# A change to a kernel

A Trainium2 kernel in raw Bass. Each change is traced through the code before it is run; then its result is given, and at the end why.

## The inputs

From the reference program:

~~~python
D_MODEL = 1024
BATCH = 1
SEQ = 1024
DEPTH = 2
N_MIXERS = 2
N_LRU_LAYERS = (DEPTH + N_MIXERS - 1) // N_MIXERS
N_RWKV_LAYERS = DEPTH // N_MIXERS
D_RNN = 1280
LRU_BLOCKS = 10
LRU_BLOCK = D_RNN // LRU_BLOCKS
CONV_WIDTH = 4
LRU_C = 8.0
LRU_MIN_RAD = 0.9
LRU_MAX_RAD = 0.999
RW_HEAD = 64
RW_HEADS = D_MODEL // RW_HEAD
LORA_DECAY = 64
LORA_AAA = 64
LORA_MV = 32
LORA_GATE = 160
N_SHIFT_MIX = 6
RW_GN_EPS = 64e-5
D_FF = ((8 * D_MODEL // 3 + 255) // 256) * 256
D_PLE = 256
RMS_EPS = 1e-6
_first_inputs = first_inputs
_narrow_inputs = first_inputs
DEPTH_2 = 1
CONV_WIDTH_2 = D_MODEL
CONV_SIZE = 31
SSM_WIDTH = D_MODEL // 2
SSM_GROUP = 16
SSM_GROUPS = SSM_WIDTH // SSM_GROUP
SSM_STATE = 64
DT_MIN = 0.001
DT_MAX = 0.1
LN_EPS = 1e-5
IN_SPLITS = (2 * CONV_WIDTH_2, CONV_WIDTH_2, SSM_WIDTH, SSM_WIDTH, D_MODEL, D_MODEL)
IN_WIDTH = sum(IN_SPLITS)
IN_OFFSETS = [int(v) for v in np.cumsum(IN_SPLITS)[:-1]]
_drawn_inputs = setup_inputs
def setup_inputs(seed=0):
    out = dict(first_inputs(seed))
    for name, value in second_inputs(seed + 1).items():
        if name != "x":
            out[name + "_2"] = value
    return out
def setup_inputs(seed=0):
    import zlib
    import numpy as np
    out = dict(_drawn_inputs(seed))
    spreads = {}
    factors = {'conv_b_2': 5.302,
     'conv_ln_gain_2': 3.648,
     'conv_ln_bias_2': 8.0,
     'ssm_lambda_re_2': 64.0,
     'ssm_lambda_im_2': 40.872,
     'ssm_log_dt_2': 44.208,
     'ssm_b_re_2': 57.296,
     'ssm_b_im_2': 58.672,
     'ssm_c_re_2': 58.928,
     'ssm_c_im_2': 56.64,
     'b_ssm_glu_2': 61.1,
     'post_norm_gain_2': 3.592}
    for name, (base, spread) in spreads.items():
        noise = np.random.default_rng([zlib.crc32(name.encode()), seed]).standard_normal(out[name].shape)
        drawn = base * np.exp(spread * noise) if base else spread * noise
        out[name] = jnp.asarray(drawn.astype(out[name].dtype))
    for name, factor in factors.items():
        out[name] = (out[name] * factor).astype(out[name].dtype)
    return out
~~~

## The kernel

This version passes the check below. Parts that the changes do not touch are left out, as marked.

~~~python
import numpy as np
import concourse.bass as bass
from concourse import mybir
from contextlib import ExitStack
P = 128
T = 1024
HALF = 512
D = 1024
DT = D // P
RNN = 1280
RT = RNN // P
FF = 2816
# ... lines 13 to 20 left out
CHUNK = 64
# ... lines 22 to 49 left out
    def passed(self, n):
        self.base += n
# ... lines 52 to 58 left out
def build(nc, A, out, stop=None, start=None):
# ... lines 60 to 63 left out
    with ctx:
# ... lines 65 to 125 left out
        def after(name, n):
            s = sig(name)
            return s.sem, s.at(n)
        def tick(name, by=1):
            return sig(name).sem, by
        def passed(counts):
            for name, n in counts.items():
                sig(name).passed(n)
# ... lines 134 to 144 left out
        class Flow:
# ... lines 146 to 192 left out
            def hi(self, act, upto):
                while self.next_hi <= min(upto, len(self.strips) - 1):
# ... lines 195 to 200 left out
                    act.activation(self.slot(whi, n), self.raw[n], ACT.Copy).then_inc(*tick("w_hi"))
# ... lines 202 to 212 left out
            def half(self, turn, h):
                return ps[self.bank_of[turn]][:, h, :]
# ... lines 215 to 218 left out
            def out(self, turn):
                return tick(f"ps_out_{self.bank_of[turn]}")
            def enter(self, pe, turn):
                if self.nth[turn] > 0:
                    pe.wait_ge(*self.free(turn))
# ... lines 224 to 249 left out
            def passed(self):
                n, j = len(self.strips), len(self.loads)
                passed({"w_in_0": 16 * ((j + 1) // 2), "w_in_1": 16 * (j // 2), "w_hi": n, "w_lo": n, "w_mm": n})
                passed({f"ps_out_{a}": n for a, n in enumerate(self.uses)})
# ... lines 254 to 311 left out
        class Fast:
# ... lines 313 to 330 left out
            def load(self, sp, q, k):
# ... lines 332 to 336 left out
                src = self.source[q][k // 2][:, :, (k % 2) * half * P:(k % 2 + 1) * half * P]
                sp.dma_start(self.block(2 + k, half), src.rearrange("m p n -> p m n")).then_inc(*tick(f"q_in_{k}", 16))
# ... lines 339 to 402 left out
            def passed(self):
                n = len(self.units)
                passed({f"q_in_{k}": 16 * n for k in range(4)})
                passed({"q_sum": 4 * n, "q_x": n, "q_p": n, "q_u": n, "q_c22": 2 * n, "q_7a": n})
        class FastOperand:
# ... lines 408 to 426 left out
            def high(self, act, i, j):
                act.wait_ge(*{0: after("n_raw", j + 1), 1: after("n_raw", 2 * j + 5), 4: after("n_raw", 2 * j + 6),
                              2: after("n_t", j + 1), 3: after("n_t", 2 * j + 6)}[i])
                act.activation(self.hx[i][:, j, :], self.lr[i][:, j, :], ACT.Copy).then_inc(*tick("n_hi"))
            def high_whole(self, act, i):
                act.wait_ge(*after("n_t", 16 if i == 6 else 20))
                act.activation(self.hx[i][:, :, :], self.lr[i][:, :, :], ACT.Copy).then_inc(*tick("n_hi"))
# ... lines 434 to 496 left out
            def passed(self):
                passed({"n_sq": DT, "n_sum": DT - 1, "n_raw": 12, "n_t": 20, "n_hi": 22, "n_lo": 12, "n_late": 4,
                        "n_norm": 1, "n_rms": 1})
        class LateOperand(FastOperand):
# ... lines 501 to 506 left out
            def high(self, act, i, j):
                act.wait_ge(*{0: after("n_raw", j + 1), 1: after("n_raw", j + 5), 2: after("n_t", j + 1)}[i])
                act.activation(self.hx[i][:, j, :], self.lr[i][:, j, :], ACT.Copy).then_inc(*tick("n_hi"))
            def high_whole(self, act, i):
                act.wait_ge(*(after("n_raw", 12) if i == 4 else after("n_t", {5: 8, 3: 12, 6: 16}[i])))
                act.activation(self.hx[i][:, :, :], self.lr[i][:, :, :], ACT.Copy).then_inc(*tick("n_hi"))
# ... lines 513 to 543 left out
            def passed(self):
                passed({"n_sq": DT, "n_sum": DT - 1, "n_raw": 12, "n_t": 16, "n_hi": 16, "n_lo": 12, "n_late": 4,
                        "n_norm": 1, "n_rms": 1})
        HX = dram("ffn_x", [len(FAST_GROUPS), 7, P, 4, HALF])
        class FastFeed:
# ... lines 549 to 584 left out
            def emit(self, block, tail, ahead=3):
# ... lines 586 to 651 left out
                def _(act):
# ... lines 653 to 664 left out
                    def high(v, i):
                        act.wait_ge(*after(f"x7_in_{i}", 16 * v))
                        act.activation(part(hx, v, i), part(lr, v, i), ACT.Copy).then_inc(*tick("x7_hi"))
# ... lines 668 to 724 left out
                    act.activation(ph, p, ACT.Copy).then_inc(*tick("p_hi"))
# ... lines 726 to 873 left out
            def passed(self):
                n, out = self.inner, self.count - self.inner
                passed({"p_in": 16, "p_hi": 1, "p_lo": 1, "gate_act": DT, "ple_done": DT, "q_g": 2 * n, "q_silu": 2 * n,
                        "q_v": n, "q_h": 2 * n, "q_t": 4 * n, "hx_g": 32 * n, "hx_e": 16 * n, "hx_s": 16 * n,
                        "q_c11": out, "q_efree": out, "q_sfree": out, "x7_hi": 21, "x7_lo": 21})
                passed({f"x7_in_{i}": 48 for i in range(7)})
# ... lines 880 to 906 left out
            def passed(self):
                passed({"tail_sq": DT, "tail_sum": DT - 1, "tail_mean": 1, "tail_r": 1})
        R_, G_ = (dram(f"rwd_{n}", [DT, P, T]) for n in "rg")
        PAIRS = T // (2 * CHUNK)
# ... lines 911 to 923 left out
        class SsmPrepare:
# ... lines 925 to 986 left out
            def states_out_of(self, act, c):
# ... lines 988 to 991 left out
                act.activation(self.two[:, :, :].rearrange("p z n -> p (z n)"), W.flat(turn), ACT.Copy).then_inc(*W.out(turn))
# ... lines 993 to 1158 left out
            def passed(self):
                passed({"sp_in": 48, "sp_dt": 1, "sp_angle": 1, "sp_mag": 1, "sp_sin": 2, "sp_chain": self.chain.n, "sp_rot": 1})
                passed({n: SU for n in ("sp_va", "sp_bt_mm", "sp_cq", "sp_gd_mm", "sp_gd")})
                passed({n: 16 * SU for n in ("sp_bt_out", "sp_cq_out", "sp_rot_out", "sp_gd_out")})
                passed({"h_kept": 16 * DT})
# ... lines 1164 to 1188 left out
        class TimeMixIn:
# ... lines 1190 to 1250 left out
            def emit(self, block, last_read):
# ... lines 1252 to 1274 left out
                def _(sp):
# ... lines 1276 to 1285 left out
                    def store(m):
# ... lines 1287 to 1289 left out
                        for i, (name, j) in enumerate((("ks", 0), ("aa", 2), ("rr", 1), ("ab", 3))):
                            sp.wait_ge(*after("op_q", 4 * m + i + 1))
                            if m >= DT - 2:
                                sp.dma_start(scan.ops[:, m, j, :], L[name](z)[:, 0:2 * CHUNK]).then_inc(*tick("scan_in_b", 16))
# ... lines 1294 to 1296 left out
                    def scan_first():
                        sp.wait_ge(*after("w_mm", at["k", DT - 1] + 1))
                        for t, name in ((scan.mask, "scan_mask"), (scan.level, "scan_level"), (scan.first, "scan_first")):
                            sp.dma_start(t[:, :, :], A[name]).then_inc(*tick("sc_const", 16))
                        sp.dma_start(scan.eye[:, :], A["scan_ident"]).then_inc(*tick("sc_const", 16))
# ... lines 1302 to 1308 left out
                        sp.dma_start(scan.ops[:, DT - 2:DT, 4, :], QD[0, :, DT - 2:DT, 4, :]).then_inc(*tick("scan_in_b", 16))
# ... lines 1310 to 1388 left out
                def _(act):
                    def x_high(z, k, src):
                        act.wait_ge(*x_free(z, k))
                        act.activation(xh[:, k, :], src, ACT.Copy).then_inc(*tick("tm_hi"))
# ... lines 1393 to 1409 left out
                    def moved(j):
# ... lines 1411 to 1414 left out
                        act.activation(qt[:, LEAD1:LEAD1 + T], W.flat(W.turn_of[n]), ACT.Copy).then_inc(*W.out(W.turn_of[n]))
                        W.hi(act, n + 3)
                    def hidden(j):
# ... lines 1418 to 1424 left out
                        act.activation(hid[j][0], p, ACT.Copy).then_inc(*tick("lora_hi"))
                    def put(key, turn, dst):
# ... lines 1427 to 1429 left out
                        act.wait_ge(*after("w_mm", at[key] + 1))
                        act.activation(stage[j % 3], W.flat(turn), ACT.Copy).then_inc(*W.out(turn))
                        act.wait_ge(*W.freed(turn))
                        act.dma_start(dst, in_pairs(stage[j % 3])).then_inc(*tick(f"tm_out_{j % 3}", 16))
                    def put_gate(j):
# ... lines 1435 to 1438 left out
                        act.activation(g_stage[:, j % 3, :], W.flat(turn), ACT.Copy).then_inc(*W.out(turn))
                        act.wait_ge(*W.freed(turn))
                        act.dma_start(in_pairs(G_[j, :, :]), in_pairs(g_stage[:, j % 3, :])).then_inc(*tick(f"tm_g_out_{j % 3}", 16))
                    def key_out(m):
# ... lines 1443 to 1450 left out
                        act.activation(L["ks"](z), W.flat(turn), ACT.Copy).then_inc(*W.out(turn))
# ... lines 1452 to 1468 left out
                    def powers(m):
# ... lines 1470 to 1473 left out
                        act.activation(pex[:, z, :, 1:1 + CHUNK], by_chunk(L["ss"](z)), ACT.Exp, scale=-DECAY).then_inc(*tick("op_p"))
                        act.wait_ge(*after("op_p", m + 1))
                        act.activation(L["ss"](z), L["ss"](z), ACT.Exp, scale=DECAY).then_inc(*tick("op_pi"))
                        act.activation(pc[:, m, :], pex[:, z, :, CHUNK], ACT.Copy).then_inc(*tick("op_pc"))
# ... lines 1478 to 1544 left out
                def _(dve):
                    def low(z, k, src):
                        dve.wait_ge(*after("tm_hi", DT * z + k + 1))
                        dve.tensor_tensor(xl[:, k, :], src, xh[:, k, :].bitcast(fp32), ALU.subtract).then_inc(*tick("tm_lo"))
# ... lines 1549 to 1604 left out
                    def finish(m):
# ... lines 1606 to 1618 left out
                        dve.tensor_tensor(by_chunk(rr), by_chunk(rr), pex[:, z, :, 1:1 + CHUNK], ALU.mult).then_inc(*tick("op_q"))
# ... lines 1620 to 1655 left out
                    dve.memset(reset[:, 0:T:CHUNK], 0.0).then_inc(*tick("op_consts"))
# ... lines 1657 to 1667 left out
            def passed(self):
                n = len(self.stored)
                passed({f"tm_out_{s}": 16 * ((n - s + 2) // 3) for s in range(3)})
                passed({"tm_x": DT, "tm_hi": 4 * DT, "tm_lo": 4 * DT, "mx_t": 3 * DT, "mx_x": 3 * DT, "x_free": 3 * (DT - 1),
                        "lora_act": 3, "lora_hi": 3, "lora_lo": 3, "w_scaled": 6, "tm_lead": 1, "op_consts": 3, "mu1": 2,
                        "op_q": 4 * DT, "g_mm": 6})
                passed({n: DT for n in ("sa_mm", "op_sq", "op_ab", "op_s", "op_p", "op_pi", "op_pc", "op_k2", "op_rk", "op_n2", "op_rksum",
                                        "op_log", "op_root", "op_kk", "op_b")})
                passed({f"op_{n}_in_{z}": 16 * DT // 2 for n in "rv" for z in range(2)})
                passed({f"tm_g_out_{s}": 16 * ((DT - s + 2) // 3) for s in range(3)})
                passed({f"op_out_{n}_{z}": 16 * DT // 2 for n in ("rr", "ks", "aa", "ab", "vv") for z in range(2)})
        @stage
        def first_layer():
            PART = (5, 5)
            with ExitStack() as c:
# ... lines 1683 to 1690 left out
                raw = at("hawk_y", [P, RT - 1, T], fp32, 72)
# ... lines 1692 to 1759 left out
                with nc.Block() as block:
# ... lines 1761 to 1824 left out
                    def _(act):
# ... lines 1826 to 1838 left out
                        def y_high(n):
# ... lines 1840 to 1842 left out
                            act.activation(ys[n][0], raw_y[n], ACT.Copy).then_inc(*tick("y_hi"))
# ... lines 1844 to 2059 left out
        def rwkv_scan(QD, pc, o, room):
            NC = T // CHUNK
            PAIRS = NC // 2
            LEVELS = 5
            RING = 4
            smask, slevel, sfirst, seye, ops, rt = room.mask, room.level, room.first, room.eye, room.ops, room.rt
            G, BK, UV, XX, Gx, NT, Wt = room.G, room.BK, room.UV, room.XX, room.Gx, room.NT, room.Wt
            AV, WA, S, grown, ys = room.AV, room.WA, room.S, room.grown, room.ys
            bank = [ps[b // 2][:, b % 2, :] for b in range(8)]
# ... lines 2069 to 2074 stand in the diff
                return t.unsqueeze(1).to_broadcast([P, DT, CHUNK])
            turn, incs = {}, []
            def claim(key, by=1):
                turn[key] = len(incs)
                incs.append(by)
            def claim_score(n):
                for h in range(2):
                    for e in range(2):
# ... lines 2083 to 2094 stand in the diff
                claim(("ys", n))
# ... lines 2096 to 2105 stand in the diff
                    for n in (n0, n0 + 1):
                        claim(("U", n), 2)
                        claim_state(n)
# ... lines 2109 to 2121 stand in the diff
                return sum(incs[t % RING:t:RING])
            def enter(pe, key):
                t = turn[key]
                if t >= RING:
                    pe.wait_ge(*after(f"ring_{t % RING}", used(t)))
            def out(key):
                return tick(f"ring_{turn[key] % RING}")
# ... lines 2129 to 2134 stand in the diff
                @block.sync
                def _(sp):
                    def load(p):
                        for h in range(2):
                            sp.wait_ge(*(after("pe_time", 4 * p) if h == 0 else after("pe_W", order(2 * p - 1, 0) + 1)))
                            sp.dma_start(ops[:, 4 * h:4 * h + 4, :, :].rearrange("p m j t -> p (m j t)"),
                                         QD[p, :, 4 * h:4 * h + 4, :, :].rearrange("p m j t -> p (m j t)"))\
                              .then_inc(*tick(f"ops_in_{h}", 16))
                    def load_rt(p):
                        if p >= 1:
                            sp.wait_ge(*after("pe_y", 2 * p))
# ... lines 2146 to 2148 left out
                    for p in range(PAIRS):
                        if p + 1 < PAIRS:
# ... lines 2151 to 2157 left out
                def _(pe):
                    def score(n):
                        x = ops[:, :, :, (n % 2) * CHUNK:(n % 2 + 1) * CHUNK]
                        for h in range(2):
# ... lines 2162 to 2165 left out
                            for e in range(2):
                                enter(pe, ("score", n, h, e))
                            for m in range(4 * h, 4 * h + 4):
                                for z, src in enumerate((BT, KT)):
                                    for e in range(2):
                                        r = half(e if z == 0 else 1 - e)
                                        mm = pe.matmul(four[place(("score", n, h, e))][r, m - 4 * h, :].rearrange("p (j t) -> p j t", j=2),
                                                       x[half(e), m, src, :], x[half(e), m, AT:RTS + 1, :],
                                                       start=True, stop=True)
                            mm.then_inc(*tick("pe_score"))
                    def raw(n):
                        x = ops[:, :, :, (n % 2) * CHUNK:(n % 2 + 1) * CHUNK]
                        for e in range(2):
                            enter(pe, ("raw", n, e))
                        for m in range(DT):
                            for z, (w, y) in enumerate(((BT, AT), (AT, BT))):
                                for e in range(2):
                                    r = half(e if z == 0 else 1 - e)
# ... lines 2184 to 2208 stand in the diff
                        else:
                            pe.wait_ge(*after("sc_XX", 2 * order(n, l - 1) + 2))
                        pe.wait_ge(*after("sc_NT", order(n, l) + 1))
                    def w_tile(n, l, m):
                        a = n % 2
                        for e in range(2):
                            mm = pe.matmul(eight[2 * a][half(e), m, :], NT[half(1 - e), a, (5 * (n // 2) + l) % 3, m, :],
# ... lines 2216 to 2222 left out
                    def w_beside_u(n, l, k):
# ... lines 2224 to 2230 left out
                        u.then_inc(*tick("pe_U"))
                    def x_step(n, l):
                        a = n % 2
                        pe.wait_ge(*after("sc_W", order(n, l) + 1))
                        for m in range(DT):
                            for e in range(2):
                                x, w = XX[half(e), n % 4, e, m, :], Wt[half(e), a, m, :]
                                mm = pe.matmul(eight[2 * a + e][half(e), m, :], w, x, start=True, stop=True)
                                if l < LEVELS - 1:
                                    mm = pe.matmul(eight[2 * a + e][half(1 - e), m, :], x, w, start=True, stop=True)
                        mm.then_inc(*tick("pe_XX"))
# ... lines 2242 to 2248 stand in the diff
                        for m in range(DT):
                            for e in range(2):
                                pe.matmul(eight[place(("WA", n))][half(e), m, :], UV[half(e), n % 4, e, m, :],
                                          XX[half(e), n % 4, e, m, :], start=True, stop=True)
                            for e in range(2):
                                mm = pe.matmul(eight[place(("AV", n))][half(e), m, :], G[half(1 - e), n % 4, e, m, 0:CHUNK],
                                               UV[half(1 - e), n % 4, e, m, :], start=True, stop=True)
                        mm.then_inc(*tick("pe_last"))
                    def u_ready(n):
                        pe.wait_ge(*gone(("AV", n)))
                        pe.wait_ge(*after("sc_S", n + 1))
                        enter(pe, ("U", n))
                    def u_tile(n, m):
                        a = n % 2
                        for e in range(2):
                            pe.matmul(eight[place(("U", n))][half(e), m, :], XX[half(e), n % 4, e, m, :], AV[half(e), a, m, :],
                                      start=True, stop=False)
                        for e in range(2):
                            mm = pe.matmul(eight[place(("U", n))][half(e), m, :], WA[half(e), a, m, :], S[half(e), a, m, :],
                                           start=False, stop=True)
                        return mm
                    def u_step(n):
                        u_ready(n)
                        for m in range(DT):
                            mm = u_tile(n, m)
                        mm.then_inc(*tick("pe_U"))
# ... lines 2275 to 2280 stand in the diff
                                mm = pe.matmul(eight[place(("S", n))][half(e), m, :], BK[:, n % 4, e, m, :], UV[:, n % 4, e, m, :],
                                               start=True, stop=True)
                        mm.then_inc(*tick("pe_S"))
                        enter(pe, ("yu", n))
                        for m in range(DT):
                            for e in range(2):
                                mm = pe.matmul(eight[place(("yu", n))][half(e), m, :], UV[:, n % 4, e, m, :],
                                               G[:, n % 4, e, m, CHUNK:2 * CHUNK], start=True, stop=True)
                        enter(pe, ("ys", n))
                        pe.wait_ge(*after("rt_in", 16 * (n // 2 + 1)))
                        for m in range(DT):
                            for e in range(2):
                                mm = pe.matmul(eight[place(("ys", n))][half(e), m, :], S[half(e), a, m, :], rt[half(e), m, a * CHUNK:(a + 1) * CHUNK],
                                               start=True, stop=True)
                        mm.then_inc(*tick("pe_y"))
# ... lines 2296 to 2302 stand in the diff
                        def w_both(l):
                            if inner:
                                for n in pair:
                                    w_step(n, l)
                        def x_both(l):
                            if inner:
                                for n in pair:
                                    x_step(n, l)
                        for z in range(2):
                            if inner and before:
                                w_step(pair[0], z)
                                w_beside_u(pair[1], z, n0 + z)
# ... lines 2315 to 2321 left out
                        w_both(2)
                        if ahead:
                            score(n1)
                        x_both(2)
                        if ahead:
# ... lines 2327 to 2333 stand in the diff
                        w_both(4)
                        if ahead:
# ... lines 2336 to 2363 stand in the diff
                        if n >= 2:
                            act.wait_ge(*after("pe_U", n - 1))
                        act.activation(WA[:, a, :, :], eight[place(("WA", n))], ACT.Copy).then_inc(*out(("WA", n)))
                        act.activation(AV[:, a, :, :], eight[place(("AV", n))], ACT.Copy).then_inc(*out(("AV", n)))
                    def u_out(n):
                        act.wait_ge(*after("pe_U", n + 1))
                        act.activation(UV[half(1), n % 4, 1, :, :], eight[place(("U", n))][half(1), :, :], ACT.Copy)\
                           .then_inc(*out(("U", n)))
                    def y_out(n):
                        act.wait_ge(*after("pe_y", n + 1))
                        if n >= 1:
                            act.wait_ge(*gone(("yu", n - 1)))
# ... lines 2376 to 2382 stand in the diff
                        pair, n0, n1 = (2 * p, 2 * p + 1), 2 * p - 2, 2 * p + 2
                        inner, before, ahead = p < PAIRS, p > 0, p < PAIRS - 1
                        def w_both(l):
                            if inner:
                                for n in pair:
# ... lines 2388 to 2390 left out
                            if before:
                                u_out(n0 + z)
                                y_out(n0 + z)
                        w_both(2)
                        if ahead:
# ... lines 2396 to 2409 stand in the diff
                        for e in range(2):
                            pl.wait_ge(*gone(("raw", n, e)))
                            pl.tensor_tensor(XX[:, n % 4, e, :, :], XX[:, n % 4, e, :, :], by_m(seye[:, :]), ALU.add)\
                              .then_inc(*tick("sc_eye_added"))
                    def level(n, l):
                        k = 5 * (n // 2) + l
                        if k >= 3:
                            pl.wait_ge(*after("pe_W", order(n, l - 3) + 1 if l >= 3 else order(n - 2, l + 2) + 1))
# ... lines 2418 to 2424 stand in the diff
                        if p == 0:
                            for n in pair:
                                eye(n)
                                ready(n)
                                level(n, 0)
                            for l in (1, 2):
                                for n in pair:
                                    level(n, l)
                        for l in (3, 4):
                            for n in pair:
                                level(n, l)
                        if p < PAIRS - 1:
                            for n in (n1, n1 + 1):
# ... lines 2438 to 2440 left out
                            for l in (1, 2):
                                for n in (n1, n1 + 1):
                                    level(n, l)
                @block.vector
                def _(dve):
                    def score_out(n):
                        for h in range(2):
                            dve.wait_ge(*after("pe_score", 2 * n + h + 1))
                            if n >= 4 and h == 0:
                                dve.wait_ge(*after("pe_y", n - 3))
# ... lines 2451 to 2454 left out
                    def raw_out(n):
                        dve.wait_ge(*after("pe_raw", n + 1))
                        if n >= 4:
                            dve.wait_ge(*after("pe_U", n - 3))
                        for e in range(2):
                            dve.tensor_tensor(XX[:, n % 4, e, :, :], eight[place(("raw", n, e))], by_m(sfirst[:, e, :]), ALU.mult)\
                               .then_inc(*out(("raw", n, e)))
# ... lines 2462 to 2472 left out
                    def u_out(n):
                        dve.wait_ge(*after("pe_U", n + 1))
                        dve.tensor_copy(UV[half(0), n % 4, 0, :, :], eight[place(("U", n))][half(0), :, :]).then_inc(*out(("U", n)))
                    def state_out(n):
                        a = n % 2
                        dve.wait_ge(*after("pe_S", n + 1))
                        dve.wait_ge(*after("sc_S", n + 1))
                        dve.tensor_tensor(grown[:, :, :], eight[place(("S", n))], S[:, a, :, :], ALU.add).then_inc(*out(("S", n)))
                        dve.wait_ge(*gone(("S", n)))
                        if n >= 1:
                            dve.wait_ge(*after("pe_y", n))
                        dve.tensor_tensor(S[:, 1 - a, :, :], grown[:, :, :], pc[:, :, n:n + 1].to_broadcast([P, DT, HEAD]), ALU.mult)\
                           .then_inc(*tick("sc_S"))
                    def y_out(n):
                        dve.wait_ge(*after("pe_y", n + 1))
                        dve.wait_ge(*gone(("ys", n)))
# ... lines 2489 to 2491 left out
                    dve.wait_ge(*after("sc_const", 64))
# ... lines 2493 to 2495 left out
                    for p in range(PAIRS + 1):
                        pair, n0, n1 = (2 * p, 2 * p + 1), 2 * p - 2, 2 * p + 2
                        inner, before, ahead = p < PAIRS, p > 0, p < PAIRS - 1
# ... lines 2499 to 2509 left out
                        if ahead:
                            score_out(n1)
                        x_both(2)
                        if ahead:
                            raw_out(n1)
                        x_both(3)
                        if ahead:
                            score_out(n1 + 1)
                            raw_out(n1 + 1)
                        x_both(4)
            passed({"sc_const": 64, "scan_in_a": 16, "scan_in_b": 160, "h_back": 16 * DT})
            passed({"ops_in_0": 16 * (PAIRS - 1), "ops_in_1": 16 * (PAIRS - 1), "rt_in": 16 * PAIRS,
# ... lines 2522 to 2528 stand in the diff
                self.W, self.o, self.hi, self.lo, self.bn, self.g, self.rs, self.sq = W, o, hi, lo, bn, g, rs, sq
                self.xs = [(hi[:, k, :], lo[:, k, :]) for k in range(DT)]
                self.vars = [W.extra(k % 2) for k in range(4)]
                self.sums = [W.extra(2 + k % 2) for k in range(DT)]
                self.vars += [W.extra(2 + k % 2) for k in range(4, DT)]
                self.at = [W.strip(A["rw_o"][m, :, :], DT) for m in range(2)]
                self.at += [W.strip(A["rw_o"][m, :, :], DT) for m in range(2, DT)]
            def emit(self, block, Y, fast):
# ... lines 2537 to 2539 left out
                def _(sp):
                    def load(k):
                        for name, dst, src in (("bn", self.bn, BN), ("g", self.g, G_)):
                            if k >= 3:
                                sp.wait_ge(*after("ro_gated", k - 2))
                            sp.dma_start(dst[:, k % 3, :], src[k, :, :]).then_inc(*tick(f"ro_{name}_in_{k % 3}", 16))
# ... lines 2546 to 2588 left out
                def _(act):
# ... lines 2590 to 2604 left out
                    def high(k):
                        act.wait_ge(*after("ro_gated", k + 1))
                        act.activation(self.hi[:, k, :], o[:, k, :], ACT.Copy).then_inc(*tick("ro_hi"))
# ... lines 2608 to 2686 left out
            def passed(self):
                passed({n: DT for n in ("ro_sum", "ro_sq", "ro_var", "ro_root", "ro_n", "ro_b", "ro_gated", "ro_hi", "ro_lo")})
                passed({f"ro_{n}_in_{k}": 16 * ((DT - k + 2) // 3) for n in ("bn", "g") for k in range(3)})
        class Tail:
# ... lines 2691 to 2705 left out
            def scalar(self, act, m):
# ... lines 2707 to 2711 left out
                for z in range(2):
                    dst = self.sums[z] if m == 0 else self.squares[z]
                    if z == 0:
                        act.activation(dst, H[:, m, :], ACT.Square, scale=self.weight[:, m:m + 1]).then_inc(*tick("tail_sq"))
                    else:
                        act.activation(dst, H[:, m, :], ACT.Square).then_inc(*tick("tail_sq"))
# ... lines 2718 to 2738 left out
            def passed(self):
                passed({"tail_sq": 2 * DT, "tail_sum": 2 * DT - 2, "tail_mean": 2, "tail_r": 2, "tail_g2": 2, "tail_weight": 1})
        ZC, GC, GS, XD = (dram(f"hyd_{n}", [DT, P, T]) for n in ("zc", "gc", "gs", "x"))
        U_, ZS = (dram(f"hyd_{n}", [SU, P, T]) for n in ("u", "zs"))
        class HybridIn:
# ... lines 2744 to 2760 left out
            def emit(self, block, last_read):
# ... lines 2762 to 2767 left out
                dst = {"zc": ZC, "u": U_, "zs": ZS, "gc": GC, "gs": GS}
# ... lines 2769 to 2788 left out
                def _(act):
                    tail.scalar_root(act, 0)
                    act.wait_ge(*after("w_mm", last_read + 1))
                    for m in range(DT):
                        act.wait_ge(*after("x12", m + 1))
                        act.activation(xh[:, m, :], tmp[m % 2], ACT.Copy).then_inc(*tick("x12_hi"))
                    tail.scalar_root(act, 1)
                    for key, n in zip(order, at):
# ... lines 2797 to 2803 left out
                        elif kind != "ca":
# ... lines 2805 to 2809 left out
                            act.dma_start(dst[kind][i, :, :], stage[:, j % 4, :]).then_inc(*tick(f"hy_out_{j % 4}", 16))
# ... lines 2811 to 2891 left out
            def passed(self):
                passed({"x12": DT, "x12_hi": DT, "x12_lo": DT, "x_done": DT, "gain": 1, "cu_lead": 1,
                        "taps": (TAPS + 1) * DT})
                passed({f"x_out_{m}": 16 for m in range(DT)})
                passed({f"hy_out_{s}": 4 * len(self.stored) for s in range(4)})
# ... lines 2897 to 2950 left out
        def hybrid():
            with ExitStack() as c:
# ... lines 2953 to 2976 left out
                with nc.Block() as block:
# ... lines 2978 to 3047 left out
                    def _(act):
# ... lines 3049 to 3054 left out
                        def y_high(m):
                            act.wait_ge(*after("glu_z", m + 1))
                            act.wait_ge(*after("w_mm", at_glu[-1] + 1))
                            act.activation(yh[:, m, :], y[:, m, :], ACT.Copy).then_inc(*tick("y_hi"))
                        def silu(k):
                            act.activation(H[:, k, :], H[:, k, :], ACT.Silu, bias=pcol("ln_b2", k)).then_inc(*tick("ln_act"))
                        def c_high(k):
                            act.wait_ge(*after("ln_y", k + 1))
                            act.activation(ch[:, k, :], H[:, k, :], ACT.Copy).then_inc(*tick("c_hi"))
                        W.hi(act, 1)
                        for m in range(SU):
                            act.activation(yh[:, m, :], y[:, m, :], ACT.Copy).then_inc(*tick("y_hi"))
# ... lines 3067 to 3084 left out
                        for m in range(DT):
                            W.hi(act, at_so[m] + 2)
                            act.wait_ge(*after("co_added", m + 1))
                            act.activation(mh[:, m, :], H[:, m, :], ACT.Copy).then_inc(*tick("m_hi"))
# ... lines 3089 to 3174 left out
        def ssm(U_, y, rs):
            HS = SC * SSM_H
            with ExitStack() as c:
# ... lines 3178 to 3192 left out
                with nc.Block() as block:
# ... lines 3194 to 3295 left out
                    def _(act):
                        def turned(k):
                            act.wait_ge(*after("pe_ut", k + 1))
                            act.activation(ut[:, 8 * k:8 * k + 8, :].rearrange("p g c -> p (g c)"), flat[1], ACT.Copy).then_inc(*tick("su_t"))
                        def states(k):
# ... lines 3301 to 3303 left out
                            act.activation(b[:, k % 2, :, :, :].rearrange("p z q c -> p (z q c)"), flat[2], ACT.Copy).then_inc(*tick("sb_b"))
# ... lines 3305 to 3499 left out
~~~

## The check

Each version is built for the chip and then run in the instruction-level simulator with its race detector on. The run must end, and the outputs must be finite and agree with the reference within bounds. A version can fail by a data race, a semaphore race, a deadlock, NaN or inf, wrong values, a read of memory that it has not written, or a refusal by the build. The simulator fills memory that was never written with NaN and refuses most reads of bytes that still belong to an earlier tile. The race detector takes semaphore waits and drains, with what follows from them, as order. Queue order serves between TensorE's matmuls and transposes, except in the row-tile case below; on another engine it does not order a compute instruction's write after an earlier compute instruction's read, whatever the distance. It also counts as data races, when nothing orders them, two engines on one PSUM bank and 32-partition quadrant, reads included; two matmuls from different row tiles of one tiling mode into one bank and quadrant; and two Pool instructions in which different Q7 cores both read or both write the same 16 partitions, the cores being counted from each operand's start partition. A wait on an engine's compute instruction covers its earlier compute instructions. Most reads of SBUF or PSUM bytes last written under another tensor's name are refused, padding included.

## Change 1, to the kernel above

~~~diff
--- before.py
+++ after.py
@@ -2069,6 +2069,7 @@
             eight = [b.rearrange("p (m t) -> p m t", m=DT) for b in bank]
             four = [b.rearrange("p (m t) -> p m t", m=4) for b in bank]
             AT, RTS, BT, KT, VT = range(5)
+            TURNED = ((AT, VT), (BT, KT))
             def half(e):
                 return slice(e * HEAD, (e + 1) * HEAD)
             def by_m(t):
@@ -2083,12 +2084,10 @@
                         claim(("score", n, h, e))
             def claim_raw(n):
                 for e in range(2):
-                    claim(("raw", n, e))
-                claim(("bx", n))
-            def claim_time(n):
-                for z in range(2):
-                    for e in range(2):
-                        claim(("time", n, z, e))
+                    claim(("raw", n, e), 2)
+            def claim_time(p, z, y):
+                for e in range(2):
+                    claim(("time", p, z, y, e), 2)
             def claim_state(n):
                 claim(("S", n))
                 claim(("yu", n))
@@ -2096,10 +2095,14 @@
             def claim_last(n):
                 claim(("WA", n))
                 claim(("AV", n))
-            for n in range(2):
-                claim_score(n)
-                claim_raw(n)
-                claim_time(n)
+            claim_score(0)
+            claim_raw(0)
+            claim_time(0, 0, 0)
+            claim_time(0, 0, 1)
+            claim_score(1)
+            claim_raw(1)
+            claim_time(0, 1, 0)
+            claim_time(0, 1, 1)
             for p in range(PAIRS + 1):
                 n0, n1 = 2 * p - 2, 2 * p + 2
                 if p > 0:
@@ -2109,13 +2112,16 @@
                 if p < PAIRS - 1:
                     claim_score(n1)
                     claim_raw(n1)
-                    claim_time(n1)
+                    claim_time(p + 1, 0, 0)
+                    claim_time(p + 1, 0, 1)
                     claim_score(n1 + 1)
                     claim_raw(n1 + 1)
-                    claim_time(n1 + 1)
+                    claim_time(p + 1, 1, 0)
                 if p < PAIRS:
                     claim_last(2 * p)
                     claim_last(2 * p + 1)
+                if p < PAIRS - 1:
+                    claim_time(p + 1, 1, 1)
             def place(key):
                 return 4 + turn[key] % RING
             def used(t):
@@ -2129,6 +2135,9 @@
             def gone(key):
                 t = turn[key]
                 return after(f"ring_{t % RING}", used(t) + incs[t])
+            def part_gone(key, n):
+                t = turn[key]
+                return after(f"ring_{t % RING}", used(t) + n)
             def order(n, l):
                 return 10 * (n // 2) + 2 * l + n % 2
             with nc.Block() as block:
@@ -2184,25 +2193,15 @@
                                     mm = pe.matmul(eight[place(("raw", n, e))][r, m, :], x[half(e), m, w, :], x[half(e), m, y, :],
                                                    start=True, stop=True)
                         mm.then_inc(*tick("pe_raw"))
-                        enter(pe, ("bx", n))
+                    def in_time(p, z, y):
+                        pe.wait_ge(*after("sc_const", 64))
+                        for e in range(2):
+                            enter(pe, ("time", p, z, y, e))
                         for m in range(DT):
                             for e in range(2):
-                                mm = pe.matmul(eight[place(("bx", n))][half(1 - e), m, :], x[half(e), m, BT, :],
-                                               x[half(e), m, AT, :], start=True, stop=True)
-                        mm.then_inc(*tick("pe_bx"))
-                    def in_time(n):
-                        x = ops[:, :, :, (n % 2) * CHUNK:(n % 2 + 1) * CHUNK]
-                        pe.wait_ge(*after("sc_const", 64))
-                        for z, pair in enumerate(((BT, KT), (AT, VT))):
-                            for e in range(2):
-                                enter(pe, ("time", n, z, e))
-                            for m in range(DT):
-                                for y, src in enumerate(pair):
-                                    for e in range(2):
-                                        r = half(e if y == 0 else 1 - e)
-                                        mm = pe.matmul(eight[place(("time", n, z, e))][r, m, :], x[half(e), m, src, :],
-                                                       seye[half(e), :], start=True, stop=True)
-                            mm.then_inc(*tick("pe_time"))
+                                mm = pe.transpose(eight[place(("time", p, z, y, e))][:, m, :],
+                                                  ops[half(e), m, TURNED[z][y], :], seye[half(e), :])
+                        mm.then_inc(*tick("pe_time"))
                     def w_ready(n, l):
                         if l == 0:
                             pe.wait_ge(*after("sc_eye_added", 2 * n + 2))
@@ -2242,7 +2241,7 @@
                     def last(n):
                         a = n % 2
                         pe.wait_ge(*after("sc_XX", 2 * order(n, LEVELS - 1) + 2))
-                        pe.wait_ge(*gone(("time", n, 1, 1)))
+                        pe.wait_ge(*gone(("time", n // 2, 0, 1, 1)))
                         pe.wait_ge(*gone(("score", n, 1, 1)))
                         enter(pe, ("WA", n))
                         enter(pe, ("AV", n))
@@ -2275,6 +2274,7 @@
                     def state(n):
                         a = n % 2
                         pe.wait_ge(*gone(("U", n)))
+                        pe.wait_ge(*gone(("time", n // 2, 1, 1, 1)))
                         enter(pe, ("S", n))
                         for m in range(DT):
                             for e in range(2):
@@ -2296,7 +2296,8 @@
                     for n in range(2):
                         score(n)
                         raw(n)
-                        in_time(n)
+                        in_time(0, n, 0)
+                        in_time(0, n, 1)
                     for p in range(PAIRS + 1):
                         pair, n0, n1 = (2 * p, 2 * p + 1), 2 * p - 2, 2 * p + 2
                         inner, before, ahead = p < PAIRS, p > 0, p < PAIRS - 1
@@ -2327,7 +2328,8 @@
                             raw(n1)
                         w_both(3)
                         if ahead:
-                            in_time(n1)
+                            in_time(p + 1, 0, 0)
+                            in_time(p + 1, 0, 1)
                         x_both(3)
                         if ahead:
                             score(n1 + 1)
@@ -2336,28 +2338,34 @@
                             raw(n1 + 1)
                         x_both(4)
                         if ahead:
-                            in_time(n1 + 1)
+                            in_time(p + 1, 1, 0)
                         if inner:
                             for n in pair:
                                 last(n)
+                        if ahead:
+                            in_time(p + 1, 1, 1)
                 @block.scalar
                 def _(act):
                     def w_out(n, l):
                         act.wait_ge(*after("pe_W", order(n, l) + 1))
                         act.activation(Wt[:, n % 2, :, :], eight[2 * (n % 2)], ACT.Copy).then_inc(*tick("sc_W"))
                     def bx_out(n):
-                        act.wait_ge(*after("pe_bx", n + 1))
                         if n >= 2:
                             act.wait_ge(*after("sc_NT", order(n - 2, LEVELS - 1) + 1))
-                        act.activation(Gx[:, n % 2, :, :], eight[place(("bx", n))], ACT.Copy).then_inc(*out(("bx", n)))
-                    def time_out(n):
-                        for z, dst in enumerate((BK, UV)):
-                            act.wait_ge(*after("pe_time", 2 * n + z + 1))
-                            if n >= 4:
-                                act.wait_ge(*after("pe_y", n - 3))
-                            for e in range(2):
-                                act.activation(dst[:, n % 4, e, :, :], eight[place(("time", n, z, e))], ACT.Copy)\
-                                   .then_inc(*out(("time", n, z, e)))
+                        for e in range(2):
+                            act.wait_ge(*part_gone(("raw", n, e), 1))
+                            act.activation(Gx[half(1 - e), n % 2, :, :], eight[place(("raw", n, e))][half(e), :, :], ACT.Copy)\
+                               .then_inc(*out(("raw", n, e)))
+                    def time_out(p, z, y):
+                        dst = (UV, BK)[z]
+                        act.wait_ge(*after("pe_time", 4 * p + 2 * z + y + 1))
+                        if p >= 2:
+                            act.wait_ge(*after("pe_y", 2 * p - 2))
+                        for e in range(2):
+                            for a in range(2):
+                                act.activation(dst[half(e if y == 0 else 1 - e), (2 * p + a) % 4, e, :, :],
+                                               eight[place(("time", p, z, y, e))][half(a), :, :], ACT.Copy)\
+                                   .then_inc(*out(("time", p, z, y, e)))
                     def last_out(n):
                         a = n % 2
                         act.wait_ge(*after("pe_last", n + 1))
@@ -2376,7 +2384,8 @@
                         act.activation(ys[:, :, :], eight[place(("ys", n))], ACT.Copy).then_inc(*out(("ys", n)))
                     for n in range(2):
                         bx_out(n)
-                        time_out(n)
+                        time_out(0, n, 0)
+                        time_out(0, n, 1)
                     for name in ("op_out_ks_0", "op_out_ks_1", "op_out_ab_0", "op_out_ab_1"):
                         act.wait_ge(*after(name, 0))
                     for p in range(PAIRS + 1):
@@ -2396,14 +2405,17 @@
                             bx_out(n1)
                         w_both(3)
                         if ahead:
-                            time_out(n1)
+                            time_out(p + 1, 0, 0)
+                            time_out(p + 1, 0, 1)
                         w_both(4)
                         if ahead:
                             bx_out(n1 + 1)
-                            time_out(n1 + 1)
+                            time_out(p + 1, 1, 0)
                         if inner:
                             for n in pair:
                                 last_out(n)
+                        if ahead:
+                            time_out(p + 1, 1, 1)
                 @block.gpsimd
                 def _(pl):
                     def eye(n):
@@ -2418,7 +2430,8 @@
                         pl.tensor_tensor(NT[:, n % 2, k % 3, :, :], Gx[:, n % 2, :, :], by_m(slevel[:, l, :]), ALU.mult)\
                           .then_inc(*tick("sc_NT"))
                     def ready(n):
-                        pl.wait_ge(*gone(("bx", n)))
+                        for e in range(2):
+                            pl.wait_ge(*gone(("raw", n, e)))
                     pl.wait_ge(*after("sc_const", 64))
                     for p in range(PAIRS):
                         pair, n1 = (2 * p, 2 * p + 1), 2 * p + 2
@@ -2522,7 +2535,7 @@
                     "pe_score": 2 * NC, "pe_time": 2 * NC, "sc_eye_added": 2 * NC})
             passed({f"ring_{b}": sum(incs[b::RING]) for b in range(RING)})
             passed({n: LEVELS * NC for n in ("pe_W", "pe_XX", "sc_W", "sc_NT")})
-            passed({n: NC for n in ("pe_raw", "pe_bx", "pe_last", "pe_U", "pe_S", "pe_y")})
+            passed({n: NC for n in ("pe_raw", "pe_last", "pe_U", "pe_S", "pe_y")})
             passed({"sc_XX": 2 * LEVELS * NC, "sc_S": NC + 1})
         class TimeMixOut:
             def __init__(self, W, o, hi, lo, bn, g, rs, sq):
~~~

### Trace

1. Hunks in order.
- `TURNED = ((AT, VT), (BT, KT))` is a new constant.
- `raw` claims now take 2 increments, `bx` is gone, and `time` is keyed (p, z, y, e) with 2 increments.
- The claim order changes, with `claim_time(p + 1, 1, 1)` after `claim_last`.
- `part_gone` waits on a partial ring count.
- PE: the `bx` matmuls go, and `in_time` becomes an fp32 `pe.transpose` of [64, 128] into [128, 64].
- `last` and `state` get new `gone(("time", ...))` waits.
- The PE call order changes.
- ACT: `bx_out` reads the raw banks into `Gx`; `time_out` makes 4 half copies into `UV` or `BK`.
- Pool: `ready` waits on the raw turns.
- `passed` drops `pe_bx`.

2. Counts. `pe_time` ticks once per `in_time`: 4 × 8 pairs = 32 = `2 * NC`. `time_out` waits for `4 * p + 2 * z + y + 1`, and the issue order (0,0), (0,1), (1,0), (1,1) gives 1..4 for p=0 and 29..32 for p=7. Each time turn gets 2 ACT ticks (a=0,1), and each raw turn one DVE and one ACT tick. The totals match the claims.

3. Ring turns. Prologue: score0 t0–3, raw0 t4–5, time(0,0,0) t6–7, time(0,0,1) t8–9, score1 t10–13, raw1 t14–15, time(0,1,0) t16–17, time(0,1,1) t18–19. For p=0: score2 20–23, raw2 24–25, time 26–29, score3 30–33, raw3 34–35, time(1,1,0) 36–37, WA0/AV0/WA1/AV1 38–41, time(1,1,1) 42–43. PE enters in this same order. Claims come in even groups except U, S, yu, ys (4 per n), so e=0 and e=1 always land in different banks. Row tiles 0 and 64 therefore never share a bank in the transposes.

4. Can `part_gone(raw, 1)` be met by the wrong increment? raw(0,0) sits on ring_0 with used=1, so ACT waits for ring_0 ≥ 2. Value 2 comes from DVE `raw_out`. ACT's own tick (3) follows its wait. The next user t8 enters at used=3. Only the DVE tick can meet the wait, it orders ACT behind DVE's bank read, and through `after("pe_raw", n + 1)` behind the matmuls. That chain replaces the removed `pe_bx` wait.

5. Deadlock? ACT order: bx0, time(0,0,0), time(0,0,1), bx1, and so on. PE entering t8 needs raw(0,0) fully gone, which needs DVE raw_out(0) and bx_out(0); both depend on raw0 only. In the loop PE `in_time(p+1,0,0)` needs score(n1) freed by DVE, which is issued before `x_both(3)`. `in_time(p+1,0,1)` needs bx_out(n1), which ACT issues before `w_both(3)`; it needs DVE `raw_out(n1)`, after DVE x_both(2), which PE has fed. score(n1+1) needs time_out(p+1,0,·), issued after ACT w_both(3). ACT w_both(4) precedes bx_out(n1+1), while PE w_both(4) precedes raw(n1+1). last(2p) enters t38/39 after raw3 is gone: bx_out(3) is ahead of last_out on ACT. time(1,1,1) at t42 needs WA0/AV0 freed by last_out(0), which needs only `pe_last`. Pool `eye(n)` now also waits for bx_out(n), whose wait `sc_NT` on level(n-2, 4) is issued earlier on Pool. No cycle appears in the printed lines.

6. `ops` reload. For h=0, `after("pe_time", 4 * p)` covers in_time(p-1,1,1), the last reader of pair p-1. For h=1 the wait is `pe_W ≥ order(2p-1, 0)+1`; for p=1 that is 2, w(1,0), which PE issues after the prologue. For p=2 it is 12, w(3,0) in iteration 1, after in_time(1,1,1) at the end of iteration 0. A wait on a PE instruction covers its earlier ones. The load wait in `score` is left out; `in_time` follows score on PE.

7. Overwriting `UV`/`BK` slots. time_out(p) writes slots (2p, 2p+1) % 4, last used by chunks 2p-4 and 2p-3. `after("pe_y", 2 * p - 2)` means state(2p-3) is complete. For p=2: pe_y ≥ 2, states 0 and 1, run early in iteration 1. DVE's earlier `u_out` write into `UV[half(0), ·, 0]` precedes state through `gone(("U", n))`. Closed by that wait.

8. Readers. `last(n)` waits for time(n//2,0,1,1), the final UV copy on ACT, covering the earlier three turns. `state(n)` waits for time(n//2,1,1,1), the final BK copy. U writes `UV[half(e), ·, e]` after `pe_U`, after last read it, as the chain u_ready → AV gone → pe_last shows.

9. Values of the turned tiles. Old: out[r = half(e if y==0 else 1-e)] = x[half(e), m, src]ᵀ. New: `ops[half(e), m, src, :]` holds 128 time columns; transposed, partitions half(a) hold chunk 2p+a. The copy sends it to `dst[half(e if y == 0 else 1 - e), (2p+a)%4, e]`. z=0 pairs UV with (AT, VT), z=1 pairs BK with (BT, KT). Both halves of each (slot, e) are written. The content is equal, provided `seye[half(e), :]` is a 64×64 identity per half, which the old matmul result xᵀ·seye required.

10. `Gx`. Old: Gx[half(1-e)] = BTᵀ·AT of head e. In `raw`, z=0 is (BT, AT) with r = half(e), in bank (raw, n, e). The new copy moves half(e) to half(1-e). Same product, unmasked in PSUM. The overwrite guard `sc_NT ≥ order(n-2, 4)+1` remains; for n=2 that is 9. The Pool level order for pair 0 is 0:(0,0), then eye/ready/level(1,0), alternating, so tick 9 is level(0,4). Pool's `ready` waits on both raw turns, covering both Gx halves.

11. Legality. Some of the new ACT copies read PSUM partitions 0–63 and write SBUF 64–127, or the reverse; each operand has its own start address with 64 channels, at starts 0 and 64. The Trainium skill's page "SBUF — State Buffer" describes each operand as one start address with a shared channel count; whether the builder accepts differing starts on ScalarE it does not say. The transpose has K=64, a 128-column stationary operand and N=64, into 128 partitions from row 0 or 64. The page "PSUM — Partial Sum Buffer" states that transposes write the input dtype uncast. The dtype of `ops` and `seye` is in lines left out; if it is an fp32r variant, an fp32 output could be refused. The printed lines do not show a mismatch. The `ops` sources are plain tensors loaded by DMA without a cast from SP.

12. PSUM bits. Each transpose overwrites its own 64 columns, and nothing accumulates in these turns. The U group (start=True then start=False per m) is unchanged, and its bank is entered only after the ring frees it. Transposes of a new tiling mode into a bank are ordered by `enter` behind the reader of the previous turn.

13. Weighing. No race, cycle or index error follows from the printed lines. The riskiest new access is ACT's read of the raw bank beside DVE, closed by `act.wait_ge(*part_gone(("raw", n, e), 1))`. The residual risk is a build refusal of the transpose shape or dtype, or of the partition-shifted copy. The forecast is a pass.

Verdict before the run: it passes the check (chance of passing: 66 in 100).

### Result

The version passed the check. It also gave the right result on a Trainium2 chip.

## Why change 1 passed

A near version failed with a data race:

~~~text
PsumBankConflict: PSUM bank conflict (core 0): Activation READ(psC) and the earlier DVE READ(psC) both use PSUM bank 4, partitions 0-31, and nothing orders them: the earlier instruction is DVE instruction #980 and engine Activation is only synchronized with DVE instructions through #977.
Prior Instruction I-21219 : DVE TensorTensor wait:S[signal42]>=42 out=[dt.float32@sc_XX_327_set:[[4096, 128], [1, 512]]] in=[dt.float32@psC_set:[[1024, 128], [1, 512]], dt.float32@sc_first_324_set:[[128, 128], [0, 8], [1, 64]]] op=AluOpType.mult  update:S[signal53]++1
[cut]
~~~

From that version to this one:

~~~diff
--- before.py
+++ after.py
@@ -2136,4 +2136,7 @@
                 t = turn[key]
                 return after(f"ring_{t % RING}", used(t) + incs[t])
+            def part_gone(key, n):
+                t = turn[key]
+                return after(f"ring_{t % RING}", used(t) + n)
             def order(n, l):
                 return 10 * (n // 2) + 2 * l + n % 2
@@ -2348,8 +2351,8 @@
                         act.activation(Wt[:, n % 2, :, :], eight[2 * (n % 2)], ACT.Copy).then_inc(*tick("sc_W"))
                     def bx_out(n):
-                        act.wait_ge(*after("pe_raw", n + 1))
                         if n >= 2:
                             act.wait_ge(*after("sc_NT", order(n - 2, LEVELS - 1) + 1))
                         for e in range(2):
+                            act.wait_ge(*part_gone(("raw", n, e), 1))
                             act.activation(Gx[half(1 - e), n % 2, :, :], eight[place(("raw", n, e))][half(e), :, :], ACT.Copy)\
                                .then_inc(*out(("raw", n, e)))
~~~

The change gives each raw bank a second reader. DVE's `raw_out` reads `eight[place(("raw", n, e))]`, and `bx_out` on ACT now reads a half of it into `Gx`. The deciding rule is that two engines may not be on one PSUM bank and quadrant unordered, reads included. The check states it, and the Trainium skill's page "PSUM — Partial Sum Buffer" reports ScalarE and VectorE reads colliding on trn2 with wrong data.

`act.wait_ge(*part_gone(("raw", n, e), 1))` keeps it right. For `("raw", 0, 0)`, turn 4, bank 4, `ring_0` stands at 1 after the score turn, and only DVE's tick can raise it to 2. ACT thus follows DVE's read and, through DVE's `after("pe_raw", n + 1)`, the matmuls. The claim of 2 holds the next PE writer until both readers finish.

In place of that wait the near version had `after("pe_raw", n + 1)`, on which `raw_out` waits too, so it orders neither reader behind the other; its `sc_NT` wait for `n >= 2` concerns chunk n - 2 on Pool. Its message shows an Activation read and DVE #980 on bank 4, partitions 0-31, with ACT synchronized only through #977. I-21219 writes `sc_XX_327_set` from `psC_set` times `sc_first_324_set`, which matches `raw_out`; the ACT side is cut, but the only wait that differs between the two versions is the one in `bx_out`. The kernel before the change had `raw_out` as the sole reader of these banks, since `bx` had its own turn.

The trace in hindsight. Step 4 decided it: `ring_0` ≥ 2 is met by DVE's `raw_out` tick alone, which orders ACT's read behind DVE's.

Left-out lines carried several steps: step 6 (the load wait in `score`), step 9 (`seye` as an identity per half), step 10 (the Pool order of `eye`/`ready`/`level` for later pairs) and step 11 (dtype of `ops` and `seye`, `HEAD` taken as 64). Step 5 traced only part of the waits.

The result settles step 11's doubts: the build accepted the transpose and the ACT copies between partition halves, and the chip run gave the right result.

To carry over. When a change adds a second engine as reader of a PSUM bank and 32-partition quadrant, check that one reader is ordered behind the other reader's completion, since a shared wait on the producing matmul orders neither; also check that the bank's release holds the next PE writer until both readers finish.
